# A change to a kernel

A Trainium2 kernel in Tile for eight cores. Each change is traced through the code before it is run; then its result is given, and at the end why.

## The inputs

From the reference program:

~~~python
D_MODEL = 1024
BATCH = 1
SEQ = 1024
DEPTH = 1
CHUNK = 64
MIX_WIDTH = D_MODEL
ATT_WIDTH = MIX_WIDTH // 2
GMLP_WIDTH = MIX_WIDTH - ATT_WIDTH
ATT_HEAD_DIM = 64
ATT_VDIM = 2 * ATT_HEAD_DIM
ATT_HEADS = ATT_WIDTH // ATT_VDIM
Q_BLOCK = 128
GMLP_BLOCK = 128
GMLP_GROUPS = 4
GMLP_GROUP_DIM = GMLP_WIDTH // GMLP_GROUPS
IN_WIDTH = 3 * ATT_WIDTH + 2 * GMLP_WIDTH
PEER_HEADS = 8
PEER_KEYS = 128
PEER_EXPERTS = PEER_KEYS * PEER_KEYS
PEER_TOPK = 16
PEER_QDIM = 256
PEER_HALF = PEER_QDIM // 2
PEER_TOKEN_BLOCK = 128
EPS = 1e-6
kernel_name = 'hybrid_diffattn_gmlp_peer_block'
_drawn_inputs = setup_float32
def setup_float32(seed: int = 0) -> dict:
    key = jax.random.key(0)
    ks = jax.random.split(key, 20)
    f32 = jnp.float32
    nrm = lambda k, shp, sc: jax.random.normal(k, shp, f32) * sc
    return {
        'x': nrm(ks[0], (BATCH, SEQ, D_MODEL), 1.0),
        'w_in': nrm(ks[1], (DEPTH, D_MODEL, IN_WIDTH), D_MODEL ** -0.5),
        'lam_q1': nrm(ks[2], (DEPTH, ATT_HEAD_DIM), 0.1),
        'lam_k1': nrm(ks[3], (DEPTH, ATT_HEAD_DIM), 0.1),
        'lam_q2': nrm(ks[4], (DEPTH, ATT_HEAD_DIM), 0.1),
        'lam_k2': nrm(ks[5], (DEPTH, ATT_HEAD_DIM), 0.1),
        'g_subln': 1.0 + nrm(ks[6], (DEPTH, ATT_VDIM), 0.02),
        'w_s': nrm(ks[7], (DEPTH, GMLP_GROUPS, GMLP_BLOCK, GMLP_BLOCK), GMLP_BLOCK ** -0.5),
        'b_s': 1.0 + nrm(ks[8], (DEPTH, GMLP_GROUPS, GMLP_BLOCK), 0.02),
        'g_gv': 1.0 + nrm(ks[9], (DEPTH, GMLP_WIDTH), 0.02),
        'g_gout': 1.0 + nrm(ks[10], (DEPTH, GMLP_WIDTH), 0.02),
        'w_out': nrm(ks[11], (DEPTH, MIX_WIDTH, D_MODEL), MIX_WIDTH ** -0.5),
        'g_mix': 1.0 + nrm(ks[12], (DEPTH, D_MODEL), 0.02),
        'g_ffn': 1.0 + nrm(ks[13], (DEPTH, D_MODEL), 0.02),
        'peer_wq': nrm(ks[14], (DEPTH, D_MODEL, PEER_HEADS * PEER_QDIM), D_MODEL ** -0.5),
        'peer_keys': nrm(ks[15], (DEPTH, PEER_HEADS, 2, PEER_KEYS, PEER_HALF), PEER_HALF ** -0.5),
        'peer_wu': nrm(ks[16], (DEPTH, PEER_EXPERTS, D_MODEL), D_MODEL ** -0.5),
        'peer_wv': nrm(ks[17], (DEPTH, PEER_EXPERTS, D_MODEL), PEER_HEADS ** -0.5),
        'g_final': 1.0 + nrm(ks[18], (D_MODEL,), 0.02),
    }
def setup_float32(seed=0):
    import zlib
    import numpy as np
    out = dict(_drawn_inputs(seed))
    spreads = {}
    factors = {'g_subln': 10.582,
     'b_s': 26.703,
     'g_gv': 21.018,
     'g_gout': 8.636,
     'g_ffn': 8.732,
     'g_final': 8.42}
    for name, (base, spread) in spreads.items():
        noise = np.random.default_rng([zlib.crc32(name.encode()), seed]).standard_normal(out[name].shape)
        drawn = base * np.exp(spread * noise) if base else spread * noise
        out[name] = __import__('jax').numpy.asarray(drawn.astype(out[name].dtype))
    for name, factor in factors.items():
        out[name] = (out[name] * factor).astype(out[name].dtype)
    return out
def setup_inputs():
    return {k: jnp.asarray(v).astype(jnp.bfloat16) for k, v in setup_float32(0).items()}
~~~

## The kernel

This version passes the check below. Parts that the changes do not touch are left out, as marked.

~~~python
import contextlib
import numpy as np
import concourse.bass as bass
from concourse import mybir
from concourse.kernels.custom_comms.mesh import (
    tile_mesh_allgather_device,
    tile_mesh_alltoall_device,
    tile_mesh_reducescatter_device,
)
BF = mybir.dt.bfloat16
F32 = mybir.dt.float32
U32 = mybir.dt.uint32
A = mybir.AluOpType
AF = mybir.ActivationFunctionType
AX = mybir.AxisListType
RG = [list(range(8))]
EPS = 1e-6
WIDTHS = [16, 8, 5, 4, 3, 2, 2, 2] + [1] * 8
STARTS = [sum(WIDTHS[:a]) for a in range(16)]
NC_ = sum(WIDTHS)
ALL8 = ("core_a", "core_b", "hbm")
def input_shard_spec():
    return {
        "x": (None, ALL8, None),
        "peer_wu": (None, ALL8, None),
        "peer_wq": (None, None, ALL8),
        "peer_keys": (None, ALL8, None, None, None),
        "peer_wv": (None, ALL8, None),
    }
def _row_tables():
    q = np.arange(1024)
    lim = (q // 64 + 1) * 64
    return np.stack([q, lim], -1).reshape(8, 128, 2).astype(np.float32)
def kernel(tc, ins, outs):
    nc = tc.nc
    V, S, G, T, SP = nc.vector, nc.scalar, nc.gpsimd, nc.tensor, nc.sync
    pid = nc.sync.partition_id()
    rtab = nc.inline_tensor(_row_tables(), name="row_tab")
    with contextlib.ExitStack() as es:
        cst = es.enter_context(tc.sbuf_pool(name="cst", bufs=1))
        big = es.enter_context(tc.sbuf_pool(name="big", bufs=1))
# ... lines 42 to 44 left out
        xb = cst.tile([128, 1024], BF, name="xb")
        SP.dma_start(xb[:], ins["x"][0])
        win = yp.tile([128, 8, 2560], BF, name="win", offset=0)
        w_in = ins["w_in"][0].rearrange("(k p) n -> p k n", p=128)
        def load_win(c):
            return SP.dma_start(win[:, :, c * 512 : (c + 1) * 512], w_in[:, :, c * 512 : (c + 1) * 512])
        rows = cst.tile([28, 128], BF, name="rows")
        SP.dma_start(rows[0:8, :], ins["g_mix"][0].rearrange("(k p) -> k p", p=128))
        SP.dma_start(win[:, :, 512:768], w_in[:, :, 512:768])
        qlim = cst.tile([128, 2], F32, name="qlim")
# ... lines 55 to 58 left out
        lamv = cst.tile([128, 4, 64], BF, name="lamv")
        for i, n in enumerate(("lam_q1", "lam_k1", "lam_q2", "lam_k2")):
            SP.dma_start(lamv[:, i, :], ins[n][:, :].to_broadcast([128, 64]))
        warm = cst.tile([128, 512], BF, name="warm")
        V.memset(warm[:], 0.0)
        ident = cst.tile([128, 128], BF, name="ident")
        G.memset(ident[:], 1.0)
        G.affine_select(ident[:], ident[:], pattern=[[-1, 128]], compare_op=A.is_equal, fill=0.0, base=0, channel_multiplier=1)
        perm = cst.tile([128, 128], BF, name="perm")
        V.tensor_copy(perm[:].rearrange("p (j i) -> p j i", j=8), ident[:].rearrange("p (i j) -> p j i", j=8))
        mhalf = cst.tile([128, 8], F32, name="mhalf")
        G.memset(mhalf[:], -0.5)
        def rstd_of(pool, ms, cols):
            r = pool.tile([128, cols], F32, name="rr", tag=f"rr{cols}", bufs=4)
            G.tensor_tensor(r[:], ms, mhalf[:, :cols], A.pow)
            return r
        colsT = cst.tile([128, 28], F32, name="colsT")
        gmixT, gffnT, gainT, bsT = colsT[:, 0:8], colsT[:, 8:16], colsT[:, 16:24], colsT[:, 24:28]
        wuT = up.tile([128, 8, 2048], BF, name="wuT", offset=0)
        x1b = cst.tile([128, 1024], BF, name="x1b")
        mineT = cst.tile([128, 8, 128], BF, name="mineT")
        keysT = cst.tile([128, 2, 128], BF, name="keysT")
        p1s = contextlib.ExitStack()
        p1 = p1s.enter_context(tc.sbuf_pool(name="ph1", bufs=1))
        sm = p1s.enter_context(tc.sbuf_pool(name="sm1", bufs=2))
        pa1 = p1s.enter_context(tc.psum_pool(name="pa1", bufs=2))
        pm1 = p1s.enter_context(tc.psum_pool(name="pm1", bufs=3))
        po1 = p1s.enter_context(tc.psum_pool(name="po1", bufs=1))
        ET = mybir.EngineType
# ... lines 88 to 90 left out
        def psa():
            return pa1.tile([128, 1024], F32, name="psa")
        def psb(dt=F32):
            return pm1.tile([128, 512 if dt == F32 else 1024], dt, name="psm")
        jnks = [p1.tile([128, 128], BF, name=f"jnk{n}") for n in range(4)]
        h = p1.tile([128, 1024], BF, name="h", tag="h2k")
        ss = sm.tile([128, 1], F32, name="ss")
        def keep_warm(n):
            wp = psb()
            for i in range(n):
                T.matmul(wp[:], warm[:, :128], warm[:], start=True, stop=True)
        kg = zp.tile([128, 8, 512], BF, name="kg", offset=16384)
        vg = zp.tile([128, 8, 512], BF, name="vg", offset=24576)
        kv_block = tc.collective(replica_groups=RG, shared_outs=[kg[:], vg[:]], sems=2)
        kv = kv_block.__enter__()
        ki = sm.tile([128, 1024], mybir.dt.int32, name="ki", tag="sn", bufs=3)
        G.iota(ki[:], pattern=[[1, 1024]], base=0, channel_multiplier=0)
        ones = zp.tile([128, 128], F32, name="ones", offset=8192)
# ... lines 109 to 111 left out
        r = p1.tile([128, 1], F32, name="rin")
        v_in = p1.tile([128, 1], F32, name="vin")
# ... lines 114 to 118 left out
        hT = p1.tile([128, 8, 128], BF, name="hT", tag="hT")
# ... lines 120 to 125 left out
        dr = zp.tile([128, 128], F32, name="dr", offset=8704)
        V.tensor_scalar(dr[:], ident[:], r[:, 0:1], None, A.mult)
        rb = zp.tile([128, 128], F32, name="rb", offset=9216)
        kT = p1.tile([128, 512], BF, name="kT", tag="t1")
        far = sm.tile([128, 1024], F32, name="far", tag="sn", bufs=3)
        dif = sm.tile([128, 1024], F32, name="dif", tag="sn", bufs=3)
        D = zp.tile([128, 1024], F32, name="D", offset=4096)
        qT = p1.tile([128, 4, 128], BF, name="qT")
        def heads_proj(c):
            ps = psb()
            for hd in range(2):
                for k in range(8):
                    T.matmul(ps[:, hd * 128 : (hd + 1) * 128], win[:, k, c + hd * 128 : c + hd * 128 + 128], hT[:, k, :], start=(k == 0), stop=(k == 7))
            return ps
        def q_ev(hp, ps_q):
            for hd in range(2):
                V.scalar_tensor_tensor(qT[:, 2 * hp + hd, :], ps_q[:, hd * 128 : (hd + 1) * 128], 0.125 * 4.0 ** (2 * hp + hd + 1), rb[:], A.mult, A.mult)
        def k_ev(hp, ps):
            V.tensor_tensor(
                kT[:, 256 * hp : 256 * hp + 256].rearrange("p (a t) -> p a t", a=2), ps[:, 0:256].rearrange("p (a t) -> p a t", a=2),
                rb[:, None, :].to_broadcast([128, 2, 128]), A.mult,
            )
# ... lines 148 to 160 left out
        vv = p1.tile([128, 512], BF, name="vv", tag="t2")
        def v_proj(ps_v, ks):
            for k in ks:
                T.matmul(ps_v[:], hT[:, k, :], win[:, k, 1024:1536], start=(k == 0), stop=(k == 7))
        tok = cst.tile([1, 8], F32, name="tok")
        i0 = kv.remote_dma_broadcast_einops(kg[:], kT[:], remote_sem=kv.sems[0], repeat="R p f -> S p R f")
        sentK = G.memset(tok[:], 0.0)
        kv.wait_inc(kv.sems[0], i0, acquire=[kg[:]])
        def after_send(d, sent):
            tc.add_manual_dep(d.ins, sent.ins.name, mybir.DependencyInfo(mybir.DependencyClass.Sync, mybir.DependencyReason.DATA), reason="exchange first")
# ... lines 171 to 173 left out
        def send_v():
            i1 = kv.remote_dma_broadcast_einops(vg[:], vv[:], remote_sem=kv.sems[1], repeat="R p f -> S p R f")
            sent = G.memset(tok[:], 0.0)
            kv.wait_inc(kv.sems[1], i1, acquire=[vg[:]])
            kv_block.__exit__(None, None, None)
            return sent
        ws = p1.tile([128, 4, 128], BF, name="ws")
        ggv = p1.tile([128, 512], BF, name="ggv")
        wo = big.tile([128, 8, 1024], BF, name="wo", tag="woxg")
        wus = [big.tile([128, 8, 1024], BF, name="wu", tag=f"wuH{n}") for n in range(2)]
        wq = zp.tile([128, 8, 256], BF, name="wq", offset=0)
        keys = p1.tile([128, 2, 128], BF, name="keys")
        def load_wu(i, sent):
            src = ins["peer_wu"][0].rearrange("(a p) d -> p a d", p=128)[:, 4 * i : 4 * i + 4, :]
            after_send(SP.dma_start(wus[i // 2][:, 4 * (i % 2) : 4 * (i % 2) + 4, :], src), sent)
        def more_loads(sent):
            def ld(dst, src):
                after_send(SP.dma_start(dst, src), sent)
            ld(rows[8:16, :], ins["g_ffn"][0].rearrange("(k p) -> k p", p=128))
            ld(rows[16:20, :], ins["g_subln"][:, :].to_broadcast([4, 128]))
            ld(rows[20:24, :], ins["g_gout"][0].rearrange("(k p) -> k p", p=128))
            ld(rows[24:28, :], ins["b_s"][0])
            ld(ws[:], ins["w_s"][0].rearrange("g t s -> t g s"))
            ld(ggv[:], ins["g_gv"][:, :].to_broadcast([128, 512]))
            w_o = ins["w_out"][0].rearrange("(k p) n -> p k n", p=128)
            ld(wo[:, 0:4], w_o[:, 0:4])
            ld(wq[:], ins["peer_wq"][0].rearrange("(k p) n -> p k n", p=128))
            ld(keys[:], ins["peer_keys"][0].rearrange("h p n d -> n (h p) d"))
            ld(wo[:, 4:8], w_o[:, 4:8])
            for i in range(3):
                load_wu(i, sent)
        mixpre = p1.tile([128, 8, 128], BF, name="mixpre", tag="h2k")
        mixT = p1.tile([128, 8, 128], BF, name="mixT", tag="hT")
        sps, nmx, zz, ees, dgs = {}, {}, {}, {}, {}
        def scores(i):
            hd, m = i // 2, i % 2
            sps[i] = psa()
            for half in range(2):
                T.matmul(
                    sps[i][:, half * 512 : (half + 1) * 512],
                    qT[64 * m : 64 * m + 64, hd, :],
                    kg[64 * m : 64 * m + 64, 4 * half : 4 * half + 4, hd * 128 : (hd + 1) * 128],
                    start=True, stop=True,
                )
        def soft(i):
            sn = sm.tile([128, 1024], F32, name="sn", tag="sn", bufs=3)
            nmax = sm.tile([128, 1], F32, name="nmax", bufs=4)
            V.tensor_tensor_reduce(sn[:], sps[i][:], D[:], -(4.0 ** -(i // 2 + 1)), 3.0e38, A.add, A.min, nmax[:])
            if i % 2:
                ees[i] = sm.tile([128, 1024], BF, name="e", tag="e1", bufs=3)
            else:
                ees[i] = zp.tile([128, 1024], BF, name="e0", bufs=3, offset=10240)
            zz[i] = sm.tile([128, 1], F32, name="z", tag=f"z{i % 2}")
            S.activation(ees[i][:], sn[:], AF.Exp, bias=nmax[:], scale=-1.0, accum_out=zz[i][:])
        def diag(i):
            rz = sm.tile([128, 1], F32, name="rz")
            V.reciprocal(rz[:], zz[i][:])
            d = sm.tile([128, 128], BF, name="dg", tag=f"dg{i % 2}")
            if i % 2:
                V.tensor_scalar(d[:], ident[:], rz[:, 0:1], nlam[:, 0:1], A.mult, A.mult)
            else:
                V.tensor_scalar(d[:], ident[:], rz[:, 0:1], None, A.mult)
            dgs[i] = d
        ats = {}
        mps = {}
        def mix_mm(hd):
            mps[hd] = []
            wide = psa() if hd == 3 else None
            for half in range(2):
                ap = wide[:, half * 512 : half * 512 + 512] if wide is not None else psb()
                mps[hd].append(ap)
                for b in range(4):
                    bb = half * 4 + b
                    for m in range(2):
                        T.matmul(ap[:, b * 128 : (b + 1) * 128], ees[2 * hd + m][:, bb * 128 : (bb + 1) * 128], dgs[2 * hd + m][:], start=(m == 0), stop=(m == 1))
        def mix_ev(hd, half, eng):
            if hd not in ats:
                ats[hd] = [sm.tile([128, 512], BF, name="aT", tag=f"aT{n}") for n in range(2)]
            (V.tensor_copy if eng is V else S.copy)(ats[hd][half][:], mps[hd][half][:])
        osb = p1.tile([128, 4, 128], F32, name="osb")
        def mix_b(hd):
            po = po1.tile([128, 512], F32, name="po")
            for b in range(8):
                T.matmul(po[:, :128], ats[hd][b // 4][:, (b % 4) * 128 : (b % 4 + 1) * 128], vg[:, b, hd * 128 : (hd + 1) * 128], start=(b == 0), stop=(b == 7))
            S.copy(osb[:, hd, :], po[:, :128])
        def mix_t(cs):
            pt = po1.tile([128, 1024], BF, name="po") if cs[0] in (0, 2) else psb(BF)
            for n, c in enumerate(cs):
                T.transpose(pt[:, n * 128 : (n + 1) * 128], mixpre[:, c, :], ident[:])
            return pt
        def mix_s(cs, pt, eng):
            for n, c in enumerate(cs):
                if eng is S:
                    S.activation(mixT[:, c, :], pt[:, n * 128 : (n + 1) * 128], AF.Copy, scale=gainT[:, c : c + 1])
                else:
                    V.tensor_scalar(mixT[:, c, :], pt[:, n * 128 : (n + 1) * 128], gainT[:, c : c + 1], None, A.mult)
        ros = {}
        sso = sm.tile([128, 4], F32, name="sso")
        def o_sq(hd):
            V.tensor_tensor_reduce(jnks[hd][:], osb[:, hd, :], osb[:, hd, :], 1.0 / 128, EPS, A.mult, A.add, sso[:, hd : hd + 1])
        def o_rstd(hp):
            ro = rstd_of(sm, sso[:, 2 * hp : 2 * hp + 2], 2)
            ros[2 * hp], ros[2 * hp + 1] = ro[:, 0:1], ro[:, 1:2]
        def o_scale(hd):
            V.tensor_scalar(mixpre[:, hd, :], osb[:, hd, :], ros[hd], None, A.mult)
        def wu_mm(et, wide=False):
            if wide is po1:
                pt = po1.tile([128, 1024], BF, name="po")[:]
            else:
                pt = pa1.tile([128, 2048], BF, name="psa")[:, 0:1024] if wide else psb(BF)[:]
            for k in range(8):
                T.transpose(pt[:, k * 128 : (k + 1) * 128], wus[et // 8][:, et % 8, k * 128 : (k + 1) * 128], ident[:])
            return pt
        wqT = yp.tile([128, 2, 1024], BF, name="wqT", offset=0)
        wk = yp.tile([128, 8, 2, 128], BF, name="wk", offset=36864)
        def wq_t(p):
            pt = psb(BF)
            for k in range(8):
                T.transpose(pt[:, k * 128 : (k + 1) * 128], wq[:, k, p * 128 : (p + 1) * 128], ident[:])
            return p, pt
        def wq_ev(p, pt, eng):
            (S.copy if eng is S else V.tensor_copy)(wqT[:, p, :], pt[:])
        def keys_t():
            pt = psb(BF)
            for i in range(2):
                T.transpose(pt[:, i * 128 : (i + 1) * 128], keys[:, i, :], ident[:])
            V.tensor_copy(keysT[:].rearrange("p a b -> p (a b)"), pt[:, :256])
        def wk_piece(p, hf, eng):
            pt = psb()
            for n in range(4):
                k = 4 * hf + n
                T.matmul(pt[:, n * 128 : (n + 1) * 128], wqT[:, p, k * 128 : (k + 1) * 128], keysT[:, p, :], start=True, stop=True)
            (S.copy if eng is S else V.tensor_copy)(wk[:, 4 * hf : 4 * hf + 4, p, :], pt[:].rearrange("p (k n) -> p k n", k=4))
        def wu_ev(et, pt, eng):
            dst = wuT[:, :, et * 128 : (et + 1) * 128]
            src = pt.rearrange("p (k t) -> p k t", k=8)
            (S.copy if eng is S else V.tensor_copy)(dst, src)
        u = p1.tile([128, 512], BF, name="u")
        gvg = p1.tile([128, 4, 128], F32, name="gvg")
        gvn = p1.tile([128, 4, 128], BF, name="gvn")
        wsT = p1.tile([128, 512], BF, name="wsT", tag="t1")
        def gains():
            pt = psb(BF)
            T.transpose(pt[:, :28], rows[:, :], ident[:28, :28])
            V.tensor_copy(colsT[:, 8:28], pt[:, 8:28])
            V.tensor_scalar(colsT[:, 16:20], colsT[:, 16:20], 0.8, None, A.mult)
        ss4 = sm.tile([128, 4], F32, name="ss4")
        pgs = {}
        def gating_mm(name, c0, ps):
            pgs[name] = ps
            for k in range(8):
                T.matmul(pgs[name], hT[:, k, :], win[:, k, c0 : c0 + 512], start=(k == 0), stop=(k == 7))
        def gating_wm():
            wsm = p1.tile([128, 4, 128], BF, name="wsm", tag="t2")
            G.affine_select(wsm[:], ws[:], pattern=[[0, 4], [-1, 128]], compare_op=A.is_ge, fill=0.0, base=0, channel_multiplier=1)
            return wsm
        def gating_act():
            S.activation(gvg[:].rearrange("p a b -> p (a b)"), pgs["gv"], AF.Gelu_apprx_tanh, scale=r[:, 0:1])
        def gating_u():
            S.activation(u[:], pgs["u"], AF.Gelu_apprx_tanh, scale=r[:, 0:1])
        def gating_sq():
            for g in range(4):
                V.tensor_tensor_reduce(jnks[g][:], gvg[:, g, :], gvg[:, g, :], 1.0 / 128, EPS, A.mult, A.add, ss4[:, g : g + 1])
        def gating_n():
            V.tensor_tensor(gvn[:].rearrange("p a b -> p (a b)"), gvg[:].rearrange("p a b -> p (a b)"), ggv[:], A.mult)
        def gating_ws(wsm, r4):
            pt = psb(BF)
            for g in range(4):
                T.transpose(pt[:, g * 128 : (g + 1) * 128], wsm[:, g, :], ident[:])
            for g in range(4):
                V.tensor_scalar(wsT[:, g * 128 : (g + 1) * 128], pt[:, g * 128 : (g + 1) * 128], r4[:, g : g + 1], None, A.mult)
        y = p1.tile([128, 4, 128], F32, name="y", tag="gvg")
        def gating_c(between):
            pg = psb()
            for g in range(4):
                T.matmul(pg[:, g * 128 : (g + 1) * 128], wsT[:, g * 128 : (g + 1) * 128], gvn[:, g, :], start=True, stop=True)
            for g in range(4):
                V.scalar_tensor_tensor(y[:, g, :], pg[:, g * 128 : (g + 1) * 128], bsT[:, g : g + 1], u[:, g * 128 : (g + 1) * 128], A.add, A.mult)
            between()
            ss4b = sm.tile([128, 4], F32, name="ss4b")
            for g in range(4):
                V.tensor_tensor_reduce(jnks[g][:], y[:, g, :], y[:, g, :], 1.0 / 128, EPS, A.mult, A.add, ss4b[:, g : g + 1])
            return rstd_of(sm, ss4b[:], 4)
        def gating_d1(r4b):
            for g in range(4):
                if g < 2:
                    V.tensor_scalar(mixpre[:, 4 + g, :], y[:, g, :], r4b[:, g : g + 1], None, A.mult)
                else:
                    S.activation(mixpre[:, 4 + g, :], y[:, g, :], AF.Copy, scale=r4b[:, g : g + 1])
        def lambda_a():
            V.tensor_tensor(lp[:], lamv[:, 0:4:2, :], lamv[:, 1:4:2, :], A.mult)
            V.tensor_reduce(ls[:], lp[:], AX.X, A.add)
            S.activation(le[:], ls[:], AF.Exp)
        def lambda_b():
            V.tensor_tensor(nlam[:], le[:, 1:2], le[:, 0:1], A.subtract)
            V.tensor_scalar(nlam[:], nlam[:], -0.2, None, A.add)
        lp = p1.tile([128, 2, 64], F32, name="lp")
        ls = sm.tile([128, 2], F32, name="ls")
        le = sm.tile([128, 2], F32, name="le")
        nlam = sm.tile([128, 1], F32, name="nlam")
# ... lines 374 to 381 left out
        for i in range(8):
            soft(i)
            if i == 3:
                S.activation(vv[:], ps_v[:], AF.Copy, scale=r[:, 0:1])
                more_loads(send_v())
# ... lines 387 to 401 left out
            if i == 4:
                keep_warm(3)
            if i == 5:
                wsm = gating_wm()
            if i == 6:
                gating_mm("gv", 2048, psb()[:])
            if i == 7:
                mix_b(0)
# ... lines 410 to 412 left out
        mix_mm(2)
        gating_mm("u", 1536, psa()[:, :512])
        mix_ev(2, 0, V)
        mix_ev(2, 1, V)
        gating_sq()
        r4 = rstd_of(sm, ss4[:], 4)
        gating_n()
        gating_u()
        mix_b(1)
        o_sq(0)
        gains()
        gating_ws(wsm, r4)
        mix_mm(3)
        mix_ev(3, 0, S)
        mix_ev(3, 1, S)
        o_sq(1)
        o_rstd(0)
        r4b = gating_c(lambda: mix_b(2))
        mix_b(3)
        o_sq(2)
        o_sq(3)
        o_rstd(1)
        keys_t()
        wq0 = wq_t(0)
        o_scale(0)
        o_scale(1)
        def w_out(half, cs):
            sl = slice(half * 512, half * 512 + 512)
            for c in cs:
                T.matmul(x1ps[half], mixT[:, c, :], wo[:, c, sl], start=False, stop=(c == 3))
        x1ps = [psa()[:, :512], psa()[:, :512]]
        pt01 = mix_t([0, 1])
        for half in range(2):
            T.matmul(x1ps[half], ident[:], xb[:, half * 512 : half * 512 + 512], start=True, stop=False)
        keep_warm(1)
        gating_d1(r4b)
        pt45 = mix_t([4, 5])
        pt67 = mix_t([6, 7])
        mix_s([0, 1], pt01, V)
        w_out(0, [0, 1])
        w_out(1, [0, 1])
        mix_s([4, 5], pt45, V)
        mix_s([6, 7], pt67, S)
        o_scale(2)
        o_scale(3)
        pt23 = mix_t([2, 3])
        mix_s([2, 3], pt23, V)
        wq_ev(*wq0, S)
        w_out(0, [4, 5, 6, 7])
        w_out(1, [4, 5, 6, 7])
        w_out(0, [2, 3])
        w_out(1, [2, 3])
        wq1 = wq_t(1)
        w0_ = wu_mm(0, po1)
        xg = big.tile([128, 2, 8, 512], BF, name="xg", tag="woxg")
        xg_block = tc.collective(replica_groups=RG, shared_outs=[xg[:]], sems=2)
        cc = xg_block.__enter__()
        xn = p1.tile([128, 1024], BF, name="xn", tag="h2k")
        ssx = sm.tile([128, 2], F32, name="ssx")
        rx = sm.tile([128, 1], F32, name="rx")
        vx = sm.tile([128, 1], F32, name="vx")
        permr = sm.tile([128, 128], BF, name="permr")
        S.copy(x1b[:, :512], x1ps[0])
        S.activation(xn[:, 512:], x1ps[1], AF.Square, scale=1.0 / 32, accum_out=ssx[:, 1:2])
        V.tensor_tensor_reduce(xn[:, :512], x1b[:, :512], x1b[:, :512], 1.0 / 1024, EPS, A.mult, A.add, ssx[:, 0:1])
        V.tensor_copy(x1b[:, 512:], x1ps[1])
        G.tensor_tensor(vx[:], ssx[:, 0:1], ssx[:, 1:2], A.add)
        G.tensor_tensor(rx[:], vx[:], mhalf[:, 0:1], A.pow)
# ... lines 481 to 498 left out
        sent2 = G.memset(tok[:], 1.0)
        load_wu(3, sent2)
        for hf in range(2):
            cc.wait_inc(cc.sems[hf], inc[hf], acquire=[xg[:, hf]])
        xg_block.__exit__(None, None, None)
        wk_piece(0, 0, S)
        wk_piece(0, 1, S)
        wu_ev(0, w0_, V)
        wk_piece(1, 0, S)
        wk_piece(1, 1, S)
        for et, where, eng in ((1, True, V), (2, True, V), (3, po1, S), (4, False, V), (5, False, V), (6, False, S), (7, True, V), (8, True, V), (9, po1, S), (10, False, V), (11, False, V)):
# ... lines 510 to 513 left out
        def psa():
            return pa.tile([128, 1024], F32, name="psa")
        def psb(dt=F32):
            return pb.tile([128, 512 if dt == F32 else 1024], dt, name="psb")
        p2 = es.enter_context(tc.sbuf_pool(name="ph2", bufs=1))
        w2 = es.enter_context(tc.sbuf_pool(name="wk2", bufs=2))
        iotaR = p2.tile([128, 128, 16], BF, name="iotaR")
        for i in range(128):
            G.memset(iotaR[:, i, :], float(i))
        startR = yp.tile([128, 16, 128], BF, name="startR", offset=12288)
        dstartR = yp.tile([128, 16, 128], BF, name="dstartR", offset=16384)
        bR = yp.tile([128, 16, 128], BF, name="bR", offset=20480)
# ... lines 526 to 530 left out
        gfin = p2.tile([64, 256], BF, name="gfin")
        for c in range(4):
            SP.dma_start(gfin[16 * c : 16 * c + 16, :], ins["g_final"][None, 256 * c : 256 * c + 256].to_broadcast([16, 256]))
        same = p2.tile([64, 64], F32, name="same")
        selp = p2.tile([64, 16], F32, name="selp")
        V.tensor_reduce(selp[:], ident[:64, :64].rearrange("p (c t) -> p t c", c=4), AX.X, A.max)
        V.tensor_scalar(same[:].rearrange("p (c t) -> p c t", c=4), selp[:, None, :].to_broadcast([64, 4, 16]), 1.0 / 1024, None, A.mult)
        selw = p2.tile([128, 112], BF, name="selw")
        V.memset(selw[:], 0.0)
        V.tensor_reduce(selw[:, 48:64], ident[:].rearrange("p (r t) -> p t r", r=8), AX.X, A.max)
        epsc = p2.tile([128, 1], F32, name="epsc")
        V.memset(epsc[:], EPS)
        x1d = nc.dram_tensor("x1d", [128, 1024], BF)
        after_send(SP.dma_start(x1d[:, :], x1b[:]), sent2)
        x1c = p2.tile([64, 8, 256], BF, name="x1c")
        for c in range(4):
            SP.dma_start(x1c[16 * c : 16 * c + 16], x1d[:, :].rearrange("(p e) d -> p e d", e=8)[:, :, 256 * c : 256 * c + 256])
        wv = zp.tile([128, 16, 1024], BF, name="wv", offset=0)
        for i in range(4):
            after_send(SP.dma_start(wv[:, 4 * i : 4 * i + 4, :], ins["peer_wv"][0].rearrange("(a p) d -> p a d", p=128)[:, 4 * i : 4 * i + 4, :]), sent2)
        def xcols(k, r0, n):
            return xg[:, k // 4, r0 : r0 + n, (k % 4) * 128 : (k % 4 + 1) * 128]
        Hs = [big.tile([128, 8, 8, 128], BF, name="H", tag=f"wuH{n}") if n == 0 else None for n in range(2)]
        u_steps = [(half, et) for half in range(2) for et in range(16)]
        def u_group(n):
            for _ in range(n):
                if not u_steps:
                    return
                half, et = u_steps.pop(0)
                ps = psb()
                for k in range(8):
                    T.matmul(ps[:], wuT[:, k, et * 128 : (et + 1) * 128], xcols(k, 4 * half, 4), start=(k == 0), stop=(k == 7))
                S.activation(Hs[et // 8][:, et % 8, 4 * half : 4 * half + 4, :].rearrange("p a b -> p (a b)"), ps[:], AF.Gelu_apprx_tanh)
        pe_order = tc.manual_schedule(engines={ET.PE, ET.DVE, ET.Activation})
        pe_order.__enter__()
        sc = yp.tile([128, 16, 128], F32, name="sc", offset=4096)
# ... lines 567 to 572 left out
        for et in range(12, 16):
            pt = pa.tile([128, 2048], BF, name="psa")[:, 0:1024]
            for k in range(8):
                T.transpose(pt[:, k * 128 : (k + 1) * 128], wus[1][:, et % 8, k * 128 : (k + 1) * 128], ident[:])
            wu_ev(et, pt, S)
            if et % 2:
                u_group(2)
        Hs[1] = big.tile([128, 8, 8, 128], BF, name="H", tag="wuH1")
        u_group(9)
        vals = p2.tile([128, 16, 16], F32, name="vals")
        idx = p2.tile([128, 16, 16], U32, name="idx")
        def top16(items, tag, width):
            for a in range(0, len(items), 2):
                pair = items[a : a + 2]
                rest = [w2.tile([128, width], F32, name=tag, bufs=4) for _ in pair]
                for v, ix, sc_ in pair:
                    V.max(v[:, 0:8], sc_)
                for (v, ix, sc_), r_ in zip(pair, rest):
                    V.match_replace(r_[:], v[:, 0:8], sc_, -3.0e38)
                for v, ix, sc_ in pair:
                    V.max_index(ix[:, 0:8], v[:, 0:8], sc_)
                for (v, ix, sc_), r_ in zip(pair, rest):
                    V.max(v[:, 8:16], r_[:])
                for (v, ix, sc_), r_ in zip(pair, rest):
                    V.max_index(ix[:, 8:16], v[:, 8:16], r_[:])
        top16([(vals[:, hp, :], idx[:, hp, :], sc[:, hp, :]) for hp in range(16)], "s2", 128)
        cand = p2.tile([128, 8, NC_], F32, name="cand")
# ... lines 600 to 607 left out
        best = p2.tile([128, 8, 16], F32, name="best")
        pos = p2.tile([128, 8, 16], U32, name="pos")
        top16([(best[:, hd, :], pos[:, hd, :], cand[:, hd, :]) for hd in range(8)], "c2", NC_)
        bs_ = p2.tile([128, 8, 16], F32, name="bs_")
        V.tensor_tensor(bs_[:], best[:], best[:, :, 0:1].to_broadcast([128, 8, 16]), A.subtract)
        be = p2.tile([128, 8, 16], F32, name="be")
        S.activation(be[:], bs_[:], AF.Exp)
        u_group(4)
        trip = p2.tile([128, 3, 8, 16], BF, name="trip")
        tr = [trip[:, i] for i in range(3)]
        idf = p2.tile([128, 2, 16, 8], BF, name="idf")
        V.tensor_copy(idf[:], idx[:].rearrange("p (h two) k -> p two k h", two=2))
        dI = p2.tile([128, 16, 8], BF, name="dI")
        V.tensor_copy(dI[:, 0, :], idf[:, 0, 0, :])
        V.tensor_tensor(dI[:, 1:16, :], idf[:, 0, 1:16, :], idf[:, 0, 0:15, :], A.subtract)
        posf = p2.tile([128, 16, 8], BF, name="posf")
        V.tensor_copy(posf[:], pos[:].rearrange("p h k -> p k h"))
        pf = posf[:].rearrange("p k h -> p (k h)")
        def trees(jobs):
            cur = [src for src, _ in jobs]
            n = 16
            while n > 2:
                nxt = [yp.tile([128, n // 2, 128], BF, name=f"tr{q_}_{n}", offset=4096 * q_ + {16: 0, 8: 2048, 4: 3072}[n]) for q_ in range(len(jobs))]
                for c_, t_ in zip(cur, nxt):
                    V.tensor_tensor(t_[:], c_[:, 0:n:2, :], c_[:, 1:n:2, :], A.add)
                cur, n = nxt, n // 2
            for c_, (_, out) in zip(cur, jobs):
                V.tensor_tensor(out, c_[:, 0, :].rearrange("p (k h) -> p k h", h=8), c_[:, 1, :].rearrange("p (k h) -> p k h", h=8), A.add)
        def by_head(t):
            return t[:].rearrange("p a (k h) -> p a k h", h=8)
        ge = yp.tile([128, 16, 128], BF, name="ge", offset=24576)
        V.tensor_tensor(ge[:], pf[:, None, :].to_broadcast([128, 16, 128]), startR[:], A.is_ge)
        mB = yp.tile([128, 16, 128], BF, name="mB", offset=32768)
        mA = yp.tile([128, 16, 128], BF, name="mA", offset=28672)
        sta = p2.tile([128, 16, 8], BF, name="sta")
# ... lines 643 to 645 left out
        bpos = p2.tile([128, 128], BF, name="bpos")
        V.tensor_tensor(bpos[:], pf, sta[:].rearrange("p k h -> p (k h)"), A.subtract)
        eq = yp.tile([128, 16, 128], BF, name="eq", offset=24576)
        V.tensor_tensor(eq[:], bpos[:, None, :].to_broadcast([128, 16, 128]), bR[:], A.is_equal)
        mC = yp.tile([128, 16, 128], BF, name="mC", offset=28672)
        V.tensor_tensor(by_head(mC), by_head(eq), idf[:, 1, :, None, :].to_broadcast([128, 16, 16, 8]), A.mult)
        trees([(mC, tr[1].rearrange("p h k -> p k h"))])
        bz = p2.tile([128, 8], F32, name="bz")
# ... lines 654 to 656 left out
        tg = p2.tile([128, 3, 8, 16], BF, name="tg")
        tile_mesh_alltoall_device(tc, tg[:], trip[:], "R p i S k -> S p i R k", replica_groups=RG)
        pt = psb(BF)
# ... lines 660 to 662 left out
        tripT = p2.tile([128, 3, 128], BF, name="tripT")
        V.tensor_copy(tripT[:].rearrange("p a b -> p (a b)"), pt[:, :384])
        gr = yp.tile([128, 8, 8, 256], BF, name="gr", offset=0)
        for j in range(8):
            ts_ = slice(16 * j, 16 * j + 16)
            o1 = w2.tile([128, 128, 16], BF, name="o1")
            o2 = w2.tile([128, 128, 16], BF, name="o2")
# ... lines 670 to 672 left out
            gs = w2.tile([128, 128, 16], BF, name="gs")
# ... lines 674 to 682 left out
        def gate(j):
            aj = up.tile([128, 16, 8, 16], BF, name="aj", bufs=2, offset=0)
            cuts = [0, 8, 12, 16] if j == 0 else [0, 8, 16]
            g4 = gr[:, j].rearrange("p r (e t) -> p e r t", e=16)
            for a, b in zip(cuts[:-1], cuts[1:]):
                hs = Hs[a // 8][:, a % 8 : a % 8 + b - a, :, 16 * j : 16 * j + 16]
                V.tensor_tensor(aj[:, a:b], hs, g4[:, a:b], A.mult)
            return aj
        recs, ssf, gjs, yjs = {}, {}, {}, {}
        seven = {}
        def open7(half):
            rec7 = up.tile([128, 512], BF, name=f"rec7{half}", offset=25600 + 1024 * half)
            block = tc.collective(replica_groups=RG, shared_outs=[rec7[:]], sems=1)
            seven[half] = (rec7, block, block.__enter__())
        def send7(half, part):
            rec7, block, c7 = seven[half]
            i7 = c7.remote_dma_broadcast_einops(rec7[:], part[:, half * 512 : half * 512 + 512], remote_sem=c7.sems[0], rearrange="R (S p) f -> S (R p) f")
            c7.wait_inc(c7.sems[0], i7, acquire=[rec7[:]])
            block.__exit__(None, None, None)
        def sum7(half):
            if half == 0:
                seven["f"] = psb()[:64, :256]
                T.matmul(seven["f"], ident[:64, :64], x1c[:, 7, :], start=True, stop=False)
            for c in (2 * half, 2 * half + 1):
                T.matmul(seven["f"], selw[:, 48 - 16 * c : 112 - 16 * c], seven[half][0][:, 256 * (c % 2) : 256 * (c % 2) + 256], start=False, stop=(c == 3))
        def v_stage(j, aj, hooks):
            part = up.tile([128, 1024], BF, name="part", bufs=3, offset=8192)
# ... lines 710 to 730 left out
            recs[j] = up.tile([64, 256], BF, name="rec", bufs=2, offset=14336)
            tile_mesh_reducescatter_device(tc, recs[j][:], part[:], "R (S p) (c f) -> S (c p) f", {"c": 4}, replica_groups=RG, op=A.add)
            return nxt
        def tail_sum(j):
            fj = up.tile([64, 256], F32, name="fj", bufs=2, offset=15360)
            jk = up.tile([64, 256], BF, name="jk", bufs=2, offset=17408)
            ssf[j] = w2.tile([64, 1], F32, name="ssf")
# ... lines 738 to 744 left out
            gjs[j] = up.tile([64, 256], F32, name="gj", bufs=2, offset=18432)
            V.tensor_tensor(gjs[j][:], fj, gfin[:], A.mult)
        def tail_norm(j):
            pt = psa()
            T.matmul(pt[:64, 0:1], same[:], ssf[j][:], start=True, stop=True)
            r = w2.tile([64, 1], F32, name="r64")
            S.activation(r[:], pt[:64, 0:1], AF.Sqrt, bias=epsc[:64, 0:1])
            V.reciprocal(r[:], r[:])
            yjs[j] = up.tile([64, 256], BF, name="yj", bufs=2, offset=20480)
            V.tensor_scalar(yjs[j][:], gjs[j][:], r[:, 0:1], None, A.mult)
        def finish(j):
            ya = up.tile([128, 1024], BF, name="ya", bufs=2, offset=21504)
            with tc.collective(replica_groups=RG, shared_outs=[ya[:]], sems=1) as cy:
                tail_norm(j)
                iy = cy.remote_dma_broadcast_einops(ya[:], yjs[j][:], remote_sem=cy.sems[0], repeat="R (c p) f -> S (R p) (c f)", sizes={"c": 4})
                cy.wait_inc(cy.sems[0], iy, acquire=[ya[:]])
            SP.dma_start(out_v[j], ya[:])
        aj = gate(0)
# ... lines 763 to 771 left out
~~~

## The check

Each version is built for the chip and then run in the instruction-level simulator with its race detector on. The run must end, and the outputs must be finite and agree with the reference within bounds. A version can fail by a data race, a semaphore race, a deadlock, NaN or inf, wrong values, a read of memory that it has not written, or a refusal by the build. The simulator fills memory that was never written with NaN and refuses most reads of bytes that still belong to an earlier tile. Tile gives a tile its slot at its first write; tiles of one tag take their slots in the order in which the code first writes them, while other ready work may be reordered; a deadlock over slots is found when the kernel is built.

## Change 1, to the kernel above

~~~diff
--- before.py
+++ after.py
@@ -68,6 +68,8 @@
         V.tensor_copy(perm[:].rearrange("p (j i) -> p j i", j=8), ident[:].rearrange("p (i j) -> p j i", j=8))
         mhalf = cst.tile([128, 8], F32, name="mhalf")
         G.memset(mhalf[:], -0.5)
+        mone = cst.tile([128, 1], F32, name="mone")
+        G.memset(mone[:], -1.0)
         def rstd_of(pool, ms, cols):
             r = pool.tile([128, cols], F32, name="rr", tag=f"rr{cols}", bufs=4)
             G.tensor_tensor(r[:], ms, mhalf[:, :cols], A.pow)
@@ -174,18 +176,16 @@
         def send_v():
             i1 = kv.remote_dma_broadcast_einops(vg[:], vv[:], remote_sem=kv.sems[1], repeat="R p f -> S p R f")
             sent = G.memset(tok[:], 0.0)
-            kv.wait_inc(kv.sems[1], i1, acquire=[vg[:]])
-            kv_block.__exit__(None, None, None)
-            return sent
+            return i1, sent
         ws = p1.tile([128, 4, 128], BF, name="ws")
         ggv = p1.tile([128, 512], BF, name="ggv")
         wo = big.tile([128, 8, 1024], BF, name="wo", tag="woxg")
         wus = [big.tile([128, 8, 1024], BF, name="wu", tag=f"wuH{n}") for n in range(2)]
         wq = zp.tile([128, 8, 256], BF, name="wq", offset=0)
         keys = p1.tile([128, 2, 128], BF, name="keys")
-        def load_wu(i, sent):
-            src = ins["peer_wu"][0].rearrange("(a p) d -> p a d", p=128)[:, 4 * i : 4 * i + 4, :]
-            after_send(SP.dma_start(wus[i // 2][:, 4 * (i % 2) : 4 * (i % 2) + 4, :], src), sent)
+        def load_wu(et, n, sent):
+            src = ins["peer_wu"][0].rearrange("(a p) d -> p a d", p=128)[:, et : et + n, :]
+            after_send(SP.dma_start(wus[et // 8][:, et % 8 : et % 8 + n, :], src), sent)
         def more_loads(sent):
             def ld(dst, src):
                 after_send(SP.dma_start(dst, src), sent)
@@ -197,11 +197,11 @@
             ld(ggv[:], ins["g_gv"][:, :].to_broadcast([128, 512]))
             w_o = ins["w_out"][0].rearrange("(k p) n -> p k n", p=128)
             ld(wo[:, 0:4], w_o[:, 0:4])
+            ld(wo[:, 4:8], w_o[:, 4:8])
             ld(wq[:], ins["peer_wq"][0].rearrange("(k p) n -> p k n", p=128))
             ld(keys[:], ins["peer_keys"][0].rearrange("h p n d -> n (h p) d"))
-            ld(wo[:, 4:8], w_o[:, 4:8])
             for i in range(3):
-                load_wu(i, sent)
+                load_wu(2 * i, 2, sent)
         mixpre = p1.tile([128, 8, 128], BF, name="mixpre", tag="h2k")
         mixT = p1.tile([128, 8, 128], BF, name="mixT", tag="hT")
         sps, nmx, zz, ees, dgs = {}, {}, {}, {}, {}
@@ -227,18 +227,22 @@
             S.activation(ees[i][:], sn[:], AF.Exp, bias=nmax[:], scale=-1.0, accum_out=zz[i][:])
         def diag(i):
             rz = sm.tile([128, 1], F32, name="rz")
-            V.reciprocal(rz[:], zz[i][:])
+            E = V if i >= 6 else G
+            if i >= 6:
+                V.reciprocal(rz[:], zz[i][:])
+            else:
+                G.tensor_tensor(rz[:], zz[i][:], mone[:], A.pow)
             d = sm.tile([128, 128], BF, name="dg", tag=f"dg{i % 2}")
             if i % 2:
-                V.tensor_scalar(d[:], ident[:], rz[:, 0:1], nlam[:, 0:1], A.mult, A.mult)
+                E.tensor_scalar(d[:], ident[:], rz[:, 0:1], nlam[:, 0:1], A.mult, A.mult)
             else:
-                V.tensor_scalar(d[:], ident[:], rz[:, 0:1], None, A.mult)
+                E.tensor_scalar(d[:], ident[:], rz[:, 0:1], None, A.mult)
             dgs[i] = d
         ats = {}
         mps = {}
         def mix_mm(hd):
             mps[hd] = []
-            wide = psa() if hd == 3 else None
+            wide = psa() if hd >= 2 else None
             for half in range(2):
                 ap = wide[:, half * 512 : half * 512 + 512] if wide is not None else psb()
                 mps[hd].append(ap)
@@ -252,12 +256,14 @@
             (V.tensor_copy if eng is V else S.copy)(ats[hd][half][:], mps[hd][half][:])
         osb = p1.tile([128, 4, 128], F32, name="osb")
         def mix_b(hd):
-            po = po1.tile([128, 512], F32, name="po")
+            po = po1.tile([128, 512], F32, name="po") if hd == 2 else psb()
             for b in range(8):
                 T.matmul(po[:, :128], ats[hd][b // 4][:, (b % 4) * 128 : (b % 4 + 1) * 128], vg[:, b, hd * 128 : (hd + 1) * 128], start=(b == 0), stop=(b == 7))
+            return po
+        def mix_o(hd, po):
             S.copy(osb[:, hd, :], po[:, :128])
         def mix_t(cs):
-            pt = po1.tile([128, 1024], BF, name="po") if cs[0] in (0, 2) else psb(BF)
+            pt = po1.tile([128, 1024], BF, name="po") if cs[0] == 0 else psb(BF)
             for n, c in enumerate(cs):
                 T.transpose(pt[:, n * 128 : (n + 1) * 128], mixpre[:, c, :], ident[:])
             return pt
@@ -271,11 +277,15 @@
         sso = sm.tile([128, 4], F32, name="sso")
         def o_sq(hd):
             V.tensor_tensor_reduce(jnks[hd][:], osb[:, hd, :], osb[:, hd, :], 1.0 / 128, EPS, A.mult, A.add, sso[:, hd : hd + 1])
-        def o_rstd(hp):
-            ro = rstd_of(sm, sso[:, 2 * hp : 2 * hp + 2], 2)
-            ros[2 * hp], ros[2 * hp + 1] = ro[:, 0:1], ro[:, 1:2]
-        def o_scale(hd):
-            V.tensor_scalar(mixpre[:, hd, :], osb[:, hd, :], ros[hd], None, A.mult)
+        def o_rstd():
+            ro = rstd_of(sm, sso[:], 4)
+            for hd in range(4):
+                ros[hd] = ro[:, hd : hd + 1]
+        def o_scale(hd, eng):
+            if eng is S:
+                S.activation(mixpre[:, hd, :], osb[:, hd, :], AF.Copy, scale=ros[hd])
+            else:
+                V.tensor_scalar(mixpre[:, hd, :], osb[:, hd, :], ros[hd], None, A.mult)
         def wu_mm(et, wide=False):
             if wide is po1:
                 pt = po1.tile([128, 1024], BF, name="po")[:]
@@ -286,8 +296,8 @@
             return pt
         wqT = yp.tile([128, 2, 1024], BF, name="wqT", offset=0)
         wk = yp.tile([128, 8, 2, 128], BF, name="wk", offset=36864)
-        def wq_t(p):
-            pt = psb(BF)
+        def wq_t(p, pool=None):
+            pt = psb(BF) if pool is None else po1.tile([128, 1024], BF, name="po")
             for k in range(8):
                 T.transpose(pt[:, k * 128 : (k + 1) * 128], wq[:, k, p * 128 : (p + 1) * 128], ident[:])
             return p, pt
@@ -319,9 +329,9 @@
             V.tensor_scalar(colsT[:, 16:20], colsT[:, 16:20], 0.8, None, A.mult)
         ss4 = sm.tile([128, 4], F32, name="ss4")
         pgs = {}
-        def gating_mm(name, c0, ps):
+        def gating_mm(name, c0, ps, ks=range(8)):
             pgs[name] = ps
-            for k in range(8):
+            for k in ks:
                 T.matmul(pgs[name], hT[:, k, :], win[:, k, c0 : c0 + 512], start=(k == 0), stop=(k == 7))
         def gating_wm():
             wsm = p1.tile([128, 4, 128], BF, name="wsm", tag="t2")
@@ -343,16 +353,18 @@
             for g in range(4):
                 V.tensor_scalar(wsT[:, g * 128 : (g + 1) * 128], pt[:, g * 128 : (g + 1) * 128], r4[:, g : g + 1], None, A.mult)
         y = p1.tile([128, 4, 128], F32, name="y", tag="gvg")
-        def gating_c(between):
+        def gating_c():
             pg = psb()
             for g in range(4):
                 T.matmul(pg[:, g * 128 : (g + 1) * 128], wsT[:, g * 128 : (g + 1) * 128], gvn[:, g, :], start=True, stop=True)
+            ss4b = sm.tile([128, 4], F32, name="ss4b")
             for g in range(4):
                 V.scalar_tensor_tensor(y[:, g, :], pg[:, g * 128 : (g + 1) * 128], bsT[:, g : g + 1], u[:, g * 128 : (g + 1) * 128], A.add, A.mult)
-            between()
-            ss4b = sm.tile([128, 4], F32, name="ss4b")
-            for g in range(4):
-                V.tensor_tensor_reduce(jnks[g][:], y[:, g, :], y[:, g, :], 1.0 / 128, EPS, A.mult, A.add, ss4b[:, g : g + 1])
+            for g in range(2):
+                S.activation(jnks[g][:], y[:, g, :], AF.Square, scale=128**-0.5, accum_out=ss4b[:, g : g + 1])
+            V.tensor_tensor_reduce(jnks[2][:], y[:, 2, :], y[:, 2, :], 1.0 / 128, EPS, A.mult, A.add, ss4b[:, 2:3])
+            V.tensor_tensor_reduce(jnks[3][:], y[:, 3, :], y[:, 3, :], 1.0 / 128, EPS, A.mult, A.add, ss4b[:, 3:4])
+            V.tensor_scalar(ss4b[:, 0:2], ss4b[:, 0:2], EPS, None, A.add)
             return rstd_of(sm, ss4b[:], 4)
         def gating_d1(r4b):
             for g in range(4):
@@ -383,7 +395,8 @@
             soft(i)
             if i == 3:
                 S.activation(vv[:], ps_v[:], AF.Copy, scale=r[:, 0:1])
-                more_loads(send_v())
+                i1, sentV = send_v()
+                more_loads(sentV)
             if i in (4, 6):
                 mix_ev((i - 4) // 2, 0, S)
             if i in (5, 7):
@@ -400,70 +413,66 @@
             if i in (3, 5):
                 mix_mm((i - 3) // 2)
             if i == 4:
-                keep_warm(3)
+                pgv = po1.tile([128, 512], F32, name="po")
+                gating_mm("gv", 2048, pgv[:], range(0, 4))
             if i == 5:
-                wsm = gating_wm()
+                gating_mm("gv", 2048, pgv[:], range(4, 8))
             if i == 6:
-                gating_mm("gv", 2048, psb()[:])
+                gating_mm("u", 1536, psb()[:])
             if i == 7:
-                mix_b(0)
+                mix_mm(2)
+        wsm = gating_wm()
+        kv.wait_inc(kv.sems[1], i1, acquire=[vg[:]])
+        kv_block.__exit__(None, None, None)
         diag(6)
         diag(7)
         gating_act()
-        mix_mm(2)
-        gating_mm("u", 1536, psa()[:, :512])
+        gating_u()
         mix_ev(2, 0, V)
         mix_ev(2, 1, V)
+        mix_mm(3)
+        mix_ev(3, 0, S)
+        mix_ev(3, 1, S)
         gating_sq()
         r4 = rstd_of(sm, ss4[:], 4)
         gating_n()
-        gating_u()
-        mix_b(1)
-        o_sq(0)
+        mb = [mix_b(0), mix_b(1)]
+        gating_ws(wsm, r4)
+        mb.append(mix_b(2))
+        mb.append(mix_b(3))
+        for hd in range(4):
+            mix_o(hd, mb[hd])
         gains()
-        gating_ws(wsm, r4)
-        mix_mm(3)
-        mix_ev(3, 0, S)
-        mix_ev(3, 1, S)
-        o_sq(1)
-        o_rstd(0)
-        r4b = gating_c(lambda: mix_b(2))
-        mix_b(3)
-        o_sq(2)
-        o_sq(3)
-        o_rstd(1)
-        keys_t()
-        wq0 = wq_t(0)
-        o_scale(0)
-        o_scale(1)
+        for hd in range(4):
+            o_sq(hd)
+        o_rstd()
+        r4b = gating_c()
+        o_scale(0, S)
+        o_scale(1, S)
+        o_scale(2, V)
+        o_scale(3, V)
         def w_out(half, cs):
             sl = slice(half * 512, half * 512 + 512)
             for c in cs:
-                T.matmul(x1ps[half], mixT[:, c, :], wo[:, c, sl], start=False, stop=(c == 3))
+                T.matmul(x1ps[half], mixT[:, c, :], wo[:, c, sl], start=False, stop=(c == 7))
         x1ps = [psa()[:, :512], psa()[:, :512]]
-        pt01 = mix_t([0, 1])
         for half in range(2):
             T.matmul(x1ps[half], ident[:], xb[:, half * 512 : half * 512 + 512], start=True, stop=False)
-        keep_warm(1)
+        pt01 = mix_t([0, 1])
+        pt23 = mix_t([2, 3])
+        mix_s([0, 1], pt01, S)
+        mix_s([2, 3], pt23, V)
         gating_d1(r4b)
+        w_out(0, [0, 1, 2, 3])
         pt45 = mix_t([4, 5])
         pt67 = mix_t([6, 7])
-        mix_s([0, 1], pt01, V)
-        w_out(0, [0, 1])
-        w_out(1, [0, 1])
         mix_s([4, 5], pt45, V)
         mix_s([6, 7], pt67, S)
-        o_scale(2)
-        o_scale(3)
-        pt23 = mix_t([2, 3])
-        mix_s([2, 3], pt23, V)
-        wq_ev(*wq0, S)
+        w_out(1, [0, 1, 2, 3])
         w_out(0, [4, 5, 6, 7])
         w_out(1, [4, 5, 6, 7])
-        w_out(0, [2, 3])
-        w_out(1, [2, 3])
         wq1 = wq_t(1)
-        w0_ = wu_mm(0, po1)
+        wq0 = wq_t(0, po1)
         xg = big.tile([128, 2, 8, 512], BF, name="xg", tag="woxg")
         xg_block = tc.collective(replica_groups=RG, shared_outs=[xg[:]], sems=2)
         cc = xg_block.__enter__()
@@ -472,12 +481,12 @@
         rx = sm.tile([128, 1], F32, name="rx")
         vx = sm.tile([128, 1], F32, name="vx")
         permr = sm.tile([128, 128], BF, name="permr")
+        S.activation(xn[:, :512], x1ps[0], AF.Square, scale=1.0 / 32, accum_out=ssx[:, 0:1])
         S.copy(x1b[:, :512], x1ps[0])
-        S.activation(xn[:, 512:], x1ps[1], AF.Square, scale=1.0 / 32, accum_out=ssx[:, 1:2])
-        V.tensor_tensor_reduce(xn[:, :512], x1b[:, :512], x1b[:, :512], 1.0 / 1024, EPS, A.mult, A.add, ssx[:, 0:1])
-        V.tensor_copy(x1b[:, 512:], x1ps[1])
-        G.tensor_tensor(vx[:], ssx[:, 0:1], ssx[:, 1:2], A.add)
-        G.tensor_tensor(rx[:], vx[:], mhalf[:, 0:1], A.pow)
+        V.tensor_scalar(vx[:], ssx[:, 0:1], EPS, None, A.add)
+        V.tensor_tensor_reduce(xn[:, 512:], x1ps[1], x1ps[1], 1.0 / 1024, vx[:, 0:1], A.mult, A.add, ssx[:, 1:2])
+        S.copy(x1b[:, 512:], x1ps[1])
+        G.tensor_tensor(rx[:], ssx[:, 1:2], mhalf[:, 0:1], A.pow)
         V.tensor_scalar(permr[:], perm[:], rx[:, 0:1], None, A.mult)
         wq_ev(*wq1, S)
         for hf in range(2):
@@ -497,16 +506,18 @@
             for hf in range(2)
         ]
         sent2 = G.memset(tok[:], 1.0)
-        load_wu(3, sent2)
+        for et, n in ((6, 2), (8, 4), (12, 4)):
+            load_wu(et, n, sent2)
         for hf in range(2):
             cc.wait_inc(cc.sems[hf], inc[hf], acquire=[xg[:, hf]])
         xg_block.__exit__(None, None, None)
+        wq_ev(*wq0, V)
+        keys_t()
+        wk_piece(1, 0, S)
+        wk_piece(1, 1, S)
         wk_piece(0, 0, S)
         wk_piece(0, 1, S)
-        wu_ev(0, w0_, V)
-        wk_piece(1, 0, S)
-        wk_piece(1, 1, S)
-        for et, where, eng in ((1, True, V), (2, True, V), (3, po1, S), (4, False, V), (5, False, V), (6, False, S), (7, True, V), (8, True, V), (9, po1, S), (10, False, V), (11, False, V)):
+        for et, where, eng in ((0, True, V), (1, True, V), (2, po1, V), (3, False, S), (4, False, V), (5, False, V)):
             wu_ev(et, wu_mm(et, where), eng)
         p1s.close()
         pa = es.enter_context(tc.psum_pool(name="pa", bufs=2))
@@ -550,7 +561,7 @@
             after_send(SP.dma_start(wv[:, 4 * i : 4 * i + 4, :], ins["peer_wv"][0].rearrange("(a p) d -> p a d", p=128)[:, 4 * i : 4 * i + 4, :]), sent2)
         def xcols(k, r0, n):
             return xg[:, k // 4, r0 : r0 + n, (k % 4) * 128 : (k % 4 + 1) * 128]
-        Hs = [big.tile([128, 8, 8, 128], BF, name="H", tag=f"wuH{n}") if n == 0 else None for n in range(2)]
+        Hs = [None, None]
         u_steps = [(half, et) for half in range(2) for et in range(16)]
         def u_group(n):
             for _ in range(n):
@@ -570,15 +581,17 @@
                 for k in range(8):
                     T.matmul(ps[:, (r % 2) * 256 : (r % 2) * 256 + 256], xcols(k, r, 1), wk[:, k], start=(k == 0), stop=(k == 7))
             S.copy(sc[:, rp * 4 : rp * 4 + 4, :].rearrange("p a b -> p (a b)"), ps[:, :512])
-        for et in range(12, 16):
+        for et in range(6, 16):
             pt = pa.tile([128, 2048], BF, name="psa")[:, 0:1024]
             for k in range(8):
-                T.transpose(pt[:, k * 128 : (k + 1) * 128], wus[1][:, et % 8, k * 128 : (k + 1) * 128], ident[:])
+                T.transpose(pt[:, k * 128 : (k + 1) * 128], wus[et // 8][:, et % 8, k * 128 : (k + 1) * 128], ident[:])
             wu_ev(et, pt, S)
+            if et == 7:
+                Hs[0] = big.tile([128, 8, 8, 128], BF, name="H", tag="wuH0")
             if et % 2:
-                u_group(2)
+                u_group(2 if et < 15 else 0)
         Hs[1] = big.tile([128, 8, 8, 128], BF, name="H", tag="wuH1")
-        u_group(9)
+        u_group(5)
         vals = p2.tile([128, 16, 16], F32, name="vals")
         idx = p2.tile([128, 16, 16], U32, name="idx")
         def top16(items, tag, width):
~~~

### Trace

1. Hunks in order.
 - `mone`: a new [128,1] F32 constant, -1.0, written on GpSimd.
 - `send_v`: no longer waits or exits; it returns `i1, sent`.
 - `load_wu(et, n, sent)`: new slicing. `more_loads` moves the second `wo` half up and loads `et` 0 to 5.
 - `diag`: work for i below 6 moves to GpSimd.
 - `mix_mm`: heads 2 and 3 take `psa`. `mix_b` takes `psm` except head 2, and its copy becomes `mix_o`.
 - `mix_t`: only [0,1] uses `po`. `o_rstd` covers four columns, and `o_scale` takes an engine.
 - `wq_t` may use `po`; `gating_mm` takes a k range.
 - `gating_c`: two sums on ScalarE, with EPS added afterwards.
 - Loop: gv in `po` at i=4 and 5, u in `psm` at i=6, `mix_mm(2)` at i=7. `gating_wm`, the `vg` wait and the block exit come after the loop.
 - Tail: a new order of `mix_ev`, `mix_b` and `w_out`, with stop at c==7.
 - Norm of x1: new statistics through `vx`, `ssx`, `rx`.
 - After `sent2`: loads of `et` 6 to 15; later `wq0` and `keys_t`.
 - Transposes of `et` 6 to 11 move to the second phase; `Hs[0]` is made after `et` 7.

2. Is `mone` written before use, and is the pow legal? `G.memset(mone[:], -1.0)` precedes every `diag`. `G.tensor_tensor(rz[:], zz[i][:], mone[:], A.pow)` has only SBUF operands, and `mhalf` already feeds that form. `zz` is a sum of exponentials, so positive. `G.tensor_scalar` reads `ident`, `rz` and `nlam`, all SBUF, and both pointer scalars are F32.

3. Do the loads cover `wus`? i=0,1,2 give `et` 0,2,4 with n=2, so 0 to 5. Then (6,2), (8,4), (12,4) fill 6 to 15. Index 6 goes to `wus[0][:, 6:8]`, 8 to `wus[1][:, 0:4]`, 12 to `wus[1][:, 4:8]`. Phase one transposes 0 to 5 and phase two 6 to 15, so all sixteen are written before they are read.

4. Can `u_group` meet `Hs[0] = None`? Its first call is at `et`=7, after `if et == 7: Hs[0] = ...`. The calls at 7, 9, 11, 13 consume steps 0 to 7, all in `Hs[0]`; at 15 it takes 0. `Hs[1]` follows, then `u_group(5)` takes 8 to 12. The total is 13, as in the old 2+2+9. `wuT` columns for step 12 were written at `et`=12.

5. Does the later wait leave `vg` unguarded? The first `vg` reader is now `mix_b(0)`, placed after `kv.wait_inc(kv.sems[1], i1, acquire=[vg[:]])`, and exit follows the wait. The semaphore and increment are unchanged, so the count is too.

6. `wsm` shares tag `t2` with `vv`, and `gating_wm()` now precedes that wait. Does the affine_select overwrite `vv` while the broadcast reads it? `vv`'s accessors are the `S.activation` and `i1`, and Tile's release waits for all accessors. Arrival of peers' data in `vg` is a separate matter from the local read. The slot rule covers it if the send counts as an accessor until its read ends; no printed line shows otherwise.

7. Tags `aT0` and `aT1` have two slots each, and `mix_ev(2,...)` and `mix_ev(3,...)` now stand before `mix_b(0)`. Deadlock? `ats[0]` and `ats[1]` hold both slots. `ats[2]` needs `mix_b(0)`; `ats[3]` needs `mix_b(1)`. On TensorE, `mix_mm(2)`, `mix_mm(3)`, `mix_b(0)`, `mix_b(1)` follow one another.
 - `mix_mm(3)` needs `diag(6)` and `diag(7)`, before `mix_ev(2)` on VectorE, and the `psa` slot that `soft(7)` frees.
 - `mix_b(0)` and `mix_b(1)` need two `psm` banks. Only u holds one, since head 1's pieces are evacuated at i=6 and i=7.
 No TensorE step in this chain waits on `mix_ev(2)`, so there is no cycle.

8. The `psm` order from there is u, mb0, mb1, ws, mb3, gains, pg, pt23, pt45, pt67, wq1. The fourth needs u freed by `gating_u`, ahead of `mix_ev(3)` on ScalarE. mb3 needs a slot such as mb0's, freed by `mix_o(0)`, which reads only mb0 and stands behind `mix_ev(3)` on ScalarE. Later ones free in code order.
 `po`: gv is freed by `gating_act`, then head 2 by `mix_o(2)`, pt01 by `mix_s`, wq0 by `wq_ev(*wq0, V)` before `wu_mm(2, po1)`. No slot waits on its own successor.

9. Accumulation groups: gv starts at k=0 and stops at k=7 over two calls in one `po` bank, and nothing else opens a group there between. Each `x1ps` half is 512 F32, one whole bank; `ident` against `xb` opens it and c=7 is last for both halves. The other half's start lies in another tile's bank.

10. `gating_c` statistics: scale 128**-0.5 inside Square gives y²/128, then EPS is added to columns 0 and 1; columns 2 and 3 take EPS as the seed. The four sums agree in form. `bsT` comes from `gains()`, called before. `o_rstd` reads all four `sso` columns after four `o_sq` calls.

11. Norm of x1. `S.activation(xn[:, :512], x1ps[0], AF.Square, scale=1.0 / 32, accum_out=ssx[:, 0:1])` has one PSUM input and is sound; `vx` is that sum plus EPS. Next is `V.tensor_tensor_reduce(xn[:, 512:], x1ps[1], x1ps[1], 1.0 / 1024, vx[:, 0:1], A.mult, A.add, ssx[:, 1:2])`. Are both tensor inputs legal? `x1ps` is `[psa()[:, :512], psa()[:, :512]]`, and `psa` comes from a `psum_pool`, so in0 and in1 are both PSUM. The Trainium skill, in its PSUM page, allows a VectorE instruction at most one tensor input from PSUM; given two, the chip reads the second as zeros and raises nothing. The exceptions named there are pointer scalars and the match pairs, and neither applies: `vx` is a pointer scalar, but the two `x1ps[1]` are tensors.
 The removed code squared `x1b[:, :512]` from SBUF on VectorE and `x1ps[1]` on ScalarE, one PSUM input each.

12. What follows if it ran as the chip does? The products are x·0, so `ssx[:, 1:2]` is just `vx`: about half the mean square. `rx` is then about 1.41 times too large, `permr` carries it, and the gathered activations of every row are scaled by it. Top-16 scores, softmax weights and the Gelu inputs all shift, so the values would be finite but wrong.

13. Remaining places. `wq_ev(*wq1, S)` precedes `wk_piece(1, ...)`; `wq_ev(*wq0, V)` and `keys_t()` precede both `wk_piece` pairs. `xn` takes `h2k` after `mixpre`'s transposes, and `y` takes `gvg`'s slot after `gating_n`. Lines 481 to 498 are left out and not judged.

14. Weighing. Slots, loads, waits and accumulation groups close; the `t2` reuse in step 6 is the softest of those. The one fault, certain on every schedule, is the pair of PSUM tensor inputs in step 11. It breaks a hardware operand rule, so a builder check would meet it first. If none exists, step 12's wrong values follow wherever the simulator models the zero read. The forecast is a refusal of that operand pair, with wrong values second; a simulator that reads both inputs normally would let the version through.

Verdict before the run: the build refuses it (chance of passing: 36 in 100).

### Result

The version was refused by the build.

~~~text
AssertionError: custom_op TENSOR_TENSOR_REDUCE: in0 and in1 are both PSUM; copy one to SBUF first
~~~

## Trying a fix

Step 11 found this: in0 and in1 of the message's TENSOR_TENSOR_REDUCE are both `x1ps[1]`, a PSUM tile. The message's remedy fits: `x1b[:, 512:]` is copied from that half anyway, so the copy goes first and the reduce reads it twice.

~~~diff
--- before.py
+++ after.py
@@ -485,6 +485,6 @@
         S.copy(x1b[:, :512], x1ps[0])
         V.tensor_scalar(vx[:], ssx[:, 0:1], EPS, None, A.add)
-        V.tensor_tensor_reduce(xn[:, 512:], x1ps[1], x1ps[1], 1.0 / 1024, vx[:, 0:1], A.mult, A.add, ssx[:, 1:2])
         S.copy(x1b[:, 512:], x1ps[1])
+        V.tensor_tensor_reduce(xn[:, 512:], x1b[:, 512:], x1b[:, 512:], 1.0 / 1024, vx[:, 0:1], A.mult, A.add, ssx[:, 1:2])
         G.tensor_tensor(rx[:], ssx[:, 1:2], mhalf[:, 0:1], A.pow)
         V.tensor_scalar(permr[:], perm[:], rx[:, 0:1], None, A.mult)
~~~

Both inputs now lie in SBUF and the copy stands before its reader, so no operand pair is refused. The kernel before the change already squared the other half from bf16 `x1b`, so the rounding is familiar. No tile or slot is added. Remaining risks are the pointer seed `vx[:, 0:1]`, which no other printed reduce uses, and a slot, space or race fault that the early refusal hid. A pass is more likely than not. Chance of passing: 73 in 100.

The patched version passed the check.

The run confirms the cause, and that the build and the simulator accept the pointer seed `vx[:, 0:1]`, one of the risks the forecast named; the patched version was not run on a chip. The patch cures the fault: VectorE now squares `x1b[:, 512:]`. It gives up reading that half straight from PSUM, so the square waits for the `S.copy` and works on bf16 values. No other printed reduce names one PSUM tile twice.

## Why change 1 failed

A VectorE instruction may take at most one tensor input from PSUM, pointer scalars and the two match pairs apart. The rule comes from the Trainium skill's PSUM page, and the builder's refusal enforces it for this reduce.

The kernel before the change kept to this. It evacuated `x1ps[0]` with `S.copy(x1b[:, :512], x1ps[0])` and squared the SBUF copy on VectorE. The other half went through a ScalarE activation with a single tensor input. The change exchanged the engines of the two halves without an evacuation before the VectorE square.

On a chip. The build refuses this version, so no program exists and nothing reaches a chip.

The trace in hindsight. Step 11 decided it: it followed `x1ps` back to `psa` and ruled out the match pairs and the pointer scalar. Its last clause, "one PSUM input each", is false: the removed VectorE square read `x1b[:, :512]` from SBUF twice and had no PSUM input, and only the ScalarE activation had one. This does not touch the verdict.

Step 7 rests partly on left-out lines: the body of `if i in (5, 7):`, which should evacuate head 1's second half, is not printed. Step 6 left the `t2` reuse hanging on whether the send counts as an accessor. Step 14 guessed that a builder check might exist, and the message settles that.

The patched version keeps the `t2` order and all the slot changes, so under the check neither doubt fails there. Step 12's finite wrong values were not run.

To carry over. When a change moves a square or a product between ScalarE and VectorE, trace both tensor inputs back to their pools: apart from the match pairs, a VectorE instruction with two tensor inputs from PSUM has one too many, and naming one PSUM tile as both in0 and in1 counts as two.
